# A change to a kernel

A Trainium2 kernel in raw Bass. Each change is traced through the code before it is run; then its result is given, and at the end why.

## The inputs

From the reference program:

~~~python
D_MODEL = 1024
BATCH = 1
SEQ = 256
DEPTH = 2
N_MIXERS = 2
N_DIFF_LAYERS = (DEPTH + 1) // 2
N_SWA_LAYERS = DEPTH // 2
DIFF_HEADS = 8
DIFF_HEAD_DIM = D_MODEL // DIFF_HEADS // 2
DIFF_Q_BLOCK = 128
SWA_Q_HEADS = 16
SWA_KV_HEADS = 4
SWA_GROUP = SWA_Q_HEADS // SWA_KV_HEADS
SWA_HEAD_DIM = D_MODEL // SWA_Q_HEADS
WINDOW = 128
SWA_BLOCK = WINDOW
ROPE_DIM = 64
ROPE_THETA = 10000.0
D_FF = 2816
CONV_WIDTH = 3
PLE_DIM = 256
EPS = 1e-6
DEPTH_2 = 1
HEAD_DIM = 64
DIL_GROUPS = ((128, 1), (512, 4), (2048, 16))
DIL_HEADS_PER_GROUP = 4
N_DIL_HEADS = DIL_HEADS_PER_GROUP * len(DIL_GROUPS)
N_SB_HEADS = 8
DIL_WIDTH = N_DIL_HEADS * HEAD_DIM
DIL_OUT_WIDTH = DIL_HEADS_PER_GROUP * HEAD_DIM
SB_WIDTH = N_SB_HEADS * HEAD_DIM
D_FF_2 = 4 * D_MODEL
BLOCK = 128
RMS_EPS = 1e-6
NEG_INF = -1e30
IN_COLS = 3 * DIL_WIDTH + 3 * SB_WIDTH + 2 * D_MODEL
_drawn_inputs = setup_inputs
def setup_inputs(seed=0):
    out = dict(first_inputs(seed))
    for name, value in second_inputs(seed + 1).items():
        if name != "x":
            out[name + "_2"] = value
    return out
def setup_inputs(seed=0):
    import zlib
    import numpy as np
    out = dict(_drawn_inputs(seed))
    spreads = {}
    factors = {'ple_norm': 5.33,
     'swa_sinks': 8.0,
     'ffn_conv_b': 3.091,
     'norm_mix_g_2': 5.211,
     'b_gate_2': 8.0,
     'norm_mlp_g_2': 3.229,
     'norm_final_g_2': 2.871}
    for name, (base, spread) in spreads.items():
        noise = np.random.default_rng([zlib.crc32(name.encode()), seed]).standard_normal(out[name].shape)
        drawn = base * np.exp(spread * noise) if base else spread * noise
        out[name] = __import__('jax').numpy.asarray(drawn.astype(out[name].dtype))
    for name, factor in factors.items():
        out[name] = (out[name] * factor).astype(out[name].dtype)
    return out
~~~

## The kernel

This version passes the check below. Parts that the changes do not touch are left out, as marked.

~~~python
import math
from contextlib import ExitStack
import numpy as np
import concourse.bass as bass
from concourse import mybir
F32 = mybir.dt.float32
F32R = mybir.dt.float32r
BF16 = mybir.dt.bfloat16
I32 = mybir.dt.int32
ALU = mybir.AluOpType
ACT = mybir.ActivationFunctionType
AX = mybir.AxisListType
P = 128
SEQ = 256
T = SEQ // P
D = 1024
KD = D // P
HALF = 512
HD = 64
# ... lines 20 to 22 left out
UNIT = 2048
# ... lines 24 to 31 left out
N_DIL = 12
SLOPES = [2.0 ** (-8.0 * (n + 1) / N_DIL) for n in range(N_DIL)]
# ... lines 34 to 38 left out
U0 = {}
_n = 0
for _name, _count in STAGES:
    U0[_name] = _n
# ... lines 43 to 55 left out
C_SWA = C_ID + P
C_DIL = C_SWA + 2 * P
C_FREQ = C_DIL + 3 * SEQ
C_COLS = C_FREQ + HD // 2
# ... lines 60 to 74 left out
def three_layer_kernel(nc, x, p, positions, attn_norm, ffn_norm, ple_norm, final_norm, diff_w_qkv,
# ... lines 76 to 79 left out
    with ExitStack() as ctx:
        def sb(name, shape, dt=F32):
            return ctx.enter_context(nc.sbuf_tensor(name, shape, dt))
        def sem(name):
            return ctx.enter_context(nc.semaphore(name))
# ... lines 85 to 88 left out
        xn = sb("xn", [P, T, D])
        xs = sb("xs", [P, KD, 2, SEQ], F32R)
        ohi = sb("ohi", [P, KD, SEQ], F32R)
        olo = sb("olo", [P, KD, SEQ], F32R)
# ... lines 93 to 95 left out
        tab = sb("tab", [P, C_COLS])
# ... lines 97 to 113 left out
        ps = ctx.enter_context(nc.psum_tensor("ps", [P, 8, HALF], F32))
        ident = tab[:, C_ID:C_ID + P]
        xhi, xlo = xs[:, :, 0, :], xs[:, :, 1, :]
        def region(first, size, pattern=None, **kw):
            v = scr[:, first:first + size]
            return v.rearrange(pattern, **kw) if pattern else v
# ... lines 120 to 137 left out
        nmax2 = stat[:, 338:346]
        esum2 = stat[:, 346:354]
        rsum2 = stat[:, 354:362]
# ... lines 141 to 153 left out
        ATd = region(9728, 512, "p (b k c) -> p b k c", b=2, k=2)
        ATs = region(9216, 1024, "p (b k c) -> p b k c", b=2, k=4)
        junk = region(10240, P)
        stg = region(8192, 6 * P, "p (a c) -> p a c", a=6)
        pst = region(8960, 1024, "p (l t c) -> p l t c", l=2, t=2)
        trg = region(4096, 4 * P, "p (a c) -> p a c", a=4)
        lamb = region(4608, 4 * HD, "p (a d) -> p a d", a=4)
        cgv = region(0, 2048, "p (b g c) -> p b g c", b=2, g=2)
        sgl = region(2048, 1024, "p (b c) -> p b c", b=2)
        hid = region(3072, 1024, "p (b c) -> p b c", b=2)
        usc = region(4096, 2048, "p (b g c) -> p b g c", b=2, g=2)
        ulow = region(7168, 1024, "p (g c) -> p g c", g=2)
        ga = pp[:, :, :].rearrange("p t (m c) -> p (t m) c", c=SEQ)
        gb = region(0, 2048, "p (m c) -> p m c", c=SEQ)
        mB = region(2048, 2048, "p (j c) -> p j c", c=HALF)
        qTa = region(2048, 1536, "p (a c) -> p a c", c=SEQ)
        kTa = region(3584, 1536, "p (a c) -> p a c", c=SEQ)
        va = region(5120, 1536, "p (t c) -> p t c", t=T)
        qTb = region(6656, 1024, "p (a c) -> p a c", c=SEQ)
        kTb = region(7680, 1024, "p (a c) -> p a c", c=SEQ)
        vb = region(8704, 1024, "p (t c) -> p t c", t=T)
        sbp = region(0, 512)
        sbm = region(512, 512)
# ... lines 177 to 184 stand in the diff
        gfin = region(6144, D)
        gmid = region(6144, D)
        raw_full = [sem(f"raw_full{s}") for s in range(RAW)]
        first_half = sem("first_half")
        first_lo = sem("first_lo")
        hi_ready = sem("hi_ready")
# ... lines 191 to 238 left out
        t_ready = sem("t_ready")
        t_free = sem("t_free")
        s_ready = sem("s_ready")
        max_ready = sem("max_ready")
        exp_ready = sem("exp_ready")
        mix_ready = sem("mix_ready")
# ... lines 245 to 250 stand in the diff
        on_ready = sem("on_ready")
        sb_hi_ready = sem("sb_hi_ready")
        oT_ready = sem("oT_ready")
        ohi_ready = sem("ohi_ready")
        olo_ready = sem("olo_ready")
        mid_ready = [sem(f"mid_ready{l}") for l in range(2)]
# ... lines 257 to 288 left out
        def rows(w, k0, kk, c0, n):
            return w[k0 * P:(k0 + kk) * P, c0:c0 + n].rearrange("(k p) n -> p k n", p=P)
# ... lines 291 to 294 left out
        for kind, cols in (("qb", 512), ("kb", 512)):
            for j in range(cols // 256):
                IN2.append((kind, j, u, 1))
                u += 1
        for kind in ("qa", "ka"):
            for j in range(3):
                IN2.append((kind, j, u, 1))
# ... lines 302 to 304 left out
        u += 3
        for j in range(8):
            IN2.append(("gl", j, u, 1))
            u += 1
        in2_bank, in2_need, in2_count = [], [], []
        last_use, next_bank, done = {}, 0, 0
# ... lines 311 to 317 stand in the diff
            done += nb
            in2_count.append(done)
            for b in banks:
# ... lines 321 to 327 stand in the diff
        T_ORDER = [f"0{name}{t}" for name in ("q0", "k0") for t in range(T)]
        T_ORDER += ["0A0", "0A1", "0A2", "0q10", "0q11", "0A3", "0k10", "0k11"] + [f"0B{n}" for n in range(4)]
        T_ORDER += [f"1{name}{t}" for name in ("k", "q0") for t in range(T)]
        for s in range(2 * N_A):
            T_ORDER.append(f"1A{s}")
# ... lines 333 to 340 stand in the diff
        S_AT = {"A": 0, "B": 8, "1": 16, "S": 32, "D": 40}
        with nc.Block() as block:
            @block.sync
            def _(sp):
                sp.dma_start(h[:, 0, :], x[0, 0:P, :]).then_inc(h_loaded[0], 16)
                sp.dma_start(stg[0:16, 5, :], attn_norm.rearrange("l (r c) -> (l r) c", c=P)).then_inc(gain0_loaded, 16)
                wq = diff_w_qkv[0]
                sp.dma_start(h[:, 1, :], x[0, P:2 * P, :]).then_inc(h_loaded[1], 16)
                def load_trig():
# ... lines 350 to 353 left out
                    sp.dma_start(tab[:, P:C_COLS], table[:, P:C_COLS]).then_inc(table_loaded, 16)
# ... lines 355 to 425 left out
                for kind, j, u, nb in IN2:
                    c0 = {"qb": c_qb, "kb": c_kb, "vb": c_vb, "qa": c_qa, "ka": c_ka, "va0": c_va,
# ... lines 428 to 456 left out
                sp.dma_start(out[0, 0:P, HALF:D], xn[:, 0, HALF:D]).then_inc(stored, 16)
                sp.wait_ge(out_dve, 1)
                sp.dma_start(out[0, 0:P, 0:HALF], xn[:, 0, 0:HALF]).then_inc(stored, 16)
                sp.wait_ge(out_dve, 2)
                sp.dma_start(out[0, P:2 * P, 0:HALF + HALF // 4], xn[:, 1, 0:HALF + HALF // 4]).then_inc(stored, 16)
                sp.wait_ge(stored, 16 * 2 * T)
            @block.gpsimd
            def _(pool):
                steps = [0]
                def settle(ins):
                    steps[0] += 1
                    ins.then_inc(pool_step, 1)
                    pool.wait_ge(pool_step, steps[0])
# ... lines 470 to 486 left out
                def o_rstd(st, qt):
                    pool.wait_ge(o_read, 8 * st + 4 * qt + 4)
# ... lines 489 to 512 left out
                for s, (pr, qt) in enumerate(SB_BLOCKS):
                    nk = P * (qt + 1)
# ... lines 515 to 530 left out
            def _(act):
                split = [0]
                tcount = [0]
                def split_hi(u, i=None):
# ... lines 535 to 537 left out
                    act.activation(whi[:, u % RING, :], raw[:, u % RAW, :], ACT.Copy).then_inc(hi_ready, 1)
                half = [0]
                def split_half(count=1):
                    for _ in range(count):
                        u, a = split[0], half[0]
                        cols = slice(a * UNIT // 2, (a + 1) * UNIT // 2)
# ... lines 544 to 550 left out
                def ahead(u):
                    if half[0]:
                        split_half()
                    while split[0] < min(u + RING, NU):
                        split_hi(split[0])
                        split[0] += 1
# ... lines 557 to 561 left out
                def copy_T(dst, src, scale=1.0):
                    act.wait_ge(t_ready, tcount[0] + 1)
                    if scale == 1.0:
                        act.activation(dst, src, ACT.Copy).then_inc(t_free, 1)
                    else:
                        act.activation(dst, src, ACT.Copy, scale=scale).then_inc(t_free, 1)
                    tcount[0] += 1
# ... lines 569 to 573 left out
                def preload(n, func):
                    act.activation(warm[:, n:n + 1], nhalf[:, 0:1], func)
                def norm_hi(n, t, hf):
                    for b in (2 * hf, 2 * hf + 1):
                        act.wait_ge(xT_ready, KD * n + 4 * t + b + 1)
                        for k in (2 * b, 2 * b + 1):
                            g = GAIN[n] + k
                            act.activation(xhi[:, k, t * P:(t + 1) * P],
                                           ps[:, 4 + b, (k % 2) * SEQ + t * P:(k % 2) * SEQ + (t + 1) * P],
                                           ACT.Identity, scale=vecT[:, g:g + 1]).then_inc(xhi_ready, 1)
                def norm_sumsq(n, t):
# ... lines 585 to 589 left out
                    act.activation(xn[:, t, :], h[:, t, :], ACT.Square, accum_out=ss[:, c:c + 1]).then_inc(sumsq_ready, 1)
# ... lines 591 to 616 left out
                def gate(l, after):
                    n = 3 + 3 * l
                    def bank(t, hf):
# ... lines 620 to 622 left out
                        act.activation(xn[:, t, hf * HALF:(hf + 1) * HALF], ps[:, 2 * t + hf, :], ACT.Sigmoid,
                                       scale=rstd[:, c:c + 1]).then_inc(gate_ready, 1)
# ... lines 625 to 636 left out
                def ffn(l):
# ... lines 638 to 652 left out
                    def hidden_hi(buf, wait):
                        act.wait_ge(hid_ready[l], wait)
                        act.activation(ohi[:, 2 * buf:2 * buf + 2, :].rearrange("p a c -> p (a c)"), hid[:, buf, :],
                                       ACT.Copy).then_inc(hhi_ready[l], 1)
# ... lines 657 to 687 left out
                def block_exp(b):
                    a = b % 2
                    act.wait_ge(max_ready, b - a + 2)
                    for j in range(2):
                        ins = act.activation(Eb[:, a, j, :], ps[:, 6 + j, a * SEQ:(a + 1) * SEQ], ACT.Exp,
                                             bias=nmax[:, b, j:j + 1], scale=1.0, accum_out=esum[:, b, j:j + 1])
                    ins.then_inc(exp_ready, 1)
                def o_copy0(st, s):
                    qt, i = BLOCKS[s]
                    b = 8 * st + s
                    act.wait_ge(o_ready, b + 1)
                    c = (4 * st + i) * P
                    act.activation(junk, ps[:, OB, 0:P], ACT.Square, scale=rsum[:, b, 0:1],
                                   accum_out=oss[:, st, qt, i:i + 1])
                    act.activation(xn[:, qt, c:c + P], ps[:, OB, 0:P], ACT.Identity, scale=rsum[:, b, 0:1])\
                        .then_inc(o_read, 1)
                first = raw[:, 0, :].rearrange("p (k n) -> p k n", k=4)
                act.dma_start(tab[:, 0:P], table[:, 0:P]).then_inc(ident_loaded, 16)
# ... lines 706 to 709 left out
                def first_hi(u, a, done):
                    cols = slice(a * UNIT // 2, (a + 1) * UNIT // 2)
                    act.wait_ge(raw_full[u], 16)
                    act.activation(whi[:, u, cols], raw[:, u, cols], ACT.Copy).then_inc(done, 1)
# ... lines 714 to 729 left out
                act.activation(lam2, lam2, ACT.Exp).then_inc(lam_exps, 1)
# ... lines 731 to 757 left out
                def o_hi(first, nt, count, qt, scaled):
                    act.wait_ge(oT_ready, count + 1)
                    src = ps[:, TB, 0:nt * P].rearrange("p (a c) -> p a c", c=P)
                    dst = ohi[:, first:first + nt, qt * P:(qt + 1) * P]
                    if scaled:
                        act.activation(dst, src, ACT.Identity, scale=subg).then_inc(ohi_ready, 1)
                    else:
                        act.activation(dst, src, ACT.Copy).then_inc(ohi_ready, 1)
# ... lines 766 to 831 left out
                def swa_exp(s):
                    act.wait_ge(max_ready, S_AT["1"] + s + 1)
                    for j in range(2):
                        ins = act.activation(Eb[:, s % 2, j, :], ps[:, 6 + s % 2, j * SEQ:(j + 1) * SEQ], ACT.Exp,
                                             bias=nmax1[:, s, j:j + 1], scale=1.0, accum_out=esum1[:, s, j:j + 1])
                    ins.then_inc(exp_ready, 1)
                def sink_exp(s):
                    g, qt, r, i = SWA_BLOCKS[s]
                    for j in range(2):
                        hd = 8 * g + 4 * r + i + j
                        ins = act.activation(sinkd[:, s, j:j + 1], sinks[:, hd:hd + 1], ACT.Exp, bias=nmax1[:, s, j:j + 1], scale=1.0)
                    ins.then_inc(sinkexp_ready, 1)
                def swa_hi(s):
                    g, qt, _, i = SWA_BLOCKS[s]
                    m = 4 * g + i // 2
                    act.wait_ge(o_ready, S_AT["1"] + s + 2)
                    act.activation(ohi[:, m:m + 3:2, qt * P:(qt + 1) * P], ps[:, OB, 0:2 * P].rearrange("p (a c) -> p a c", c=P),
                                   ACT.Copy).then_inc(swa_hi_ready, 1)
# ... lines 850 to 885 left out
                for t in range(T):
                    act.wait_ge(hg_ready, t + 1)
                    act.wait_ge(sumsq_ready, 13 + t)
                    act.activation(xn[:, t, :], hg[:, t, :], ACT.Square, accum_out=ssg[:, t:t + 1]).then_inc(sumsqg_ready, 1)
# ... lines 890 to 892 left out
                def sb_sigmoids(s):
                    pr, qt = SB_BLOCKS[s]
                    nk = P * (qt + 1)
                    act.wait_ge(s_ready, S_AT["S"] + s + 1)
                    for buf, sign in ((sbm, -1.0), (sbp, 1.0)):
                        ins = act.activation(buf[:, 0:2 * nk].rearrange("p (j c) -> p j c", j=2), ps[:, 6:8, 0:nk],
                                             ACT.Sigmoid, scale=sign)
                    ins.then_inc(sb_l, 1)
                def sb_copy(s):
                    pr, qt = SB_BLOCKS[s]
                    n = 2 * (qt + 1) * P
                    copy_T(ETs[:, 0:n], ps[:, TB, 0:n])
                def sb_hi(s):
                    pr, qt = SB_BLOCKS[s]
# ... lines 907 to 924 stand in the diff
                        ins = act.activation(v[:, m, :], v[:, m, :], ACT.Sigmoid, bias=vecT[:, c:c + 1], scale=1.0)
                        if m % 2:
                            ins.then_inc(gates_ready, 1)
                MAX2 = 32
                for n in range(3, 5):
                    ahead(IN2[n][2])
                for s in range(9):
                    if s > 1:
                        sb_hi(s - 2)
                    if s:
                        sb_copy(s - 1)
                    if s < 8:
                        sb_sigmoids(s)
# ... lines 938 to 953 stand in the diff
                for j in range(4):
                    if j == 1:
                        gates(ga, 0, range(6, 8))
                    act.wait_ge(merged, j + 1)
                    act.activation(xhi[:, 2 * j:2 * j + 2, :], mB[:, j, :].rearrange("p (a c) -> p a c", c=SEQ), ACT.Copy)\
# ... lines 959 to 968 left out
                def relu_hi(it, i=None):
# ... lines 970 to 972 left out
                    act.activation(rel[:, b, :].rearrange("p (j c) -> p j c", j=2), ps[:, bank:bank + 2, SEQ:2 * SEQ],
                                   ACT.Copy).then_inc(rlow_read, 1)
                    act.wait_ge(sq_ready, at(it + 1, MLP_TURN, i))
                    act.activation(ohi[:, 2 * b:2 * b + 2, :].rearrange("p a c -> p (a c)"), rsq[:, b, :], ACT.Copy)\
# ... lines 977 to 989 left out
                def last_squares(t, c0, c1, n, parts):
                    act.wait_ge(h_ready, 4 * 7 + parts)
                    act.activation(xn[:, t, c0:c1], h[:, t, c0:c1], ACT.Square, accum_out=ssl[:, n:n + 1]).then_inc(sumsq_ready, 1)
                def last_half(t, c0, gains):
                    act.wait_ge(rstd_ready, 17 + t)
                    act.wait_ge(gained, gains)
                    act.activation(xn[:, t, c0:D], pp[:, t, c0:D], ACT.Copy, scale=rstd[:, 16 + t:17 + t]).then_inc(out_act, 1)
# ... lines 997 to 1005 left out
                act.dma_start(out[0, P:2 * P, HALF + q // 2:D], xn[:, 1, HALF + q // 2:D]).then_inc(stored, 16)
            @block.vector
            def _(dve):
                split = [0]
                steps = [0]
                def settle(ins):
                    steps[0] += 1
                    ins.then_inc(dve_step, 1)
                    dve.wait_ge(dve_step, steps[0])
                def split_lo(u, i=None):
                    dve.wait_ge(hi_ready, at(u + 1, TURN, i))
                    dve.tensor_tensor(wlo[:, u % RING, :], raw[:, u % RAW, :], whi[:, u % RING, :].bitcast(F32),
                                      ALU.subtract).then_inc(lo_ready, 1)
                half, halved = [0], [0]
                def split_half(count=1):
                    for _ in range(count):
                        u, a = split[0], half[0]
                        cols = slice(a * UNIT // 2, (a + 1) * UNIT // 2)
# ... lines 1024 to 1038 left out
                def ahead(u):
                    if half[0]:
                        split_half()
                    while split[0] < min(u + RING, NU):
                        split_lo(split[0])
                        split[0] += 1
# ... lines 1045 to 1059 left out
                def residual(name, u, t, hf):
                    res_done(name, u, t, hf)
                    v = h[:, t, hf * HALF:(hf + 1) * HALF]
                    dve.tensor_tensor(v, ps[:, 2 * t + hf, :], v, ALU.add).then_inc(h_ready, 1)
# ... lines 1064 to 1124 left out
                def rope_add(c, t, heads):
                    w = heads * HD
                    dve.wait_ge(rope_read, 2 * c + t + 1)
                    dve.tensor_tensor(rotA[:, t, 0:w], rotA[:, t, 0:w], rotB[:, t, 0:w], ALU.add).then_inc(rope_ready, 1)
# ... lines 1129 to 1133 left out
                def gate(l, t, hf):
                    cols = slice(hf * HALF, (hf + 1) * HALF)
# ... lines 1136 to 1138 left out
                    dve.tensor_tensor(xn[:, t, cols], xn[:, t, cols], pp[:, t, cols], ALU.mult).then_inc(prod_ready, 1)
                    dve.wait_ge(prod_ready, n)
                    dve.tensor_tensor(h[:, t, cols], h[:, t, cols], xn[:, t, cols], ALU.add).then_inc(h_ready, 1)
                def ffn(l):
                    u0 = U0[f"ffn{l}"]
                    def sums(it, gv, i=None):
                        scaled_up = usc[:, it % 2, gv, :].rearrange("p (j c) -> p j c", j=2)
                        dve.wait_ge(low_read[l], at(2 * it + gv + 1, 2 * FFN_TURN, i))
                        dve.tensor_tensor(scaled_up, ps[:, 4 + 2 * gv:6 + 2 * gv, 0:SEQ],
                                          ulow[:, gv, :].rearrange("p (j c) -> p j c", j=2), ALU.add).then_inc(summed[l], 1)
# ... lines 1149 to 1153 left out
                    def taps(it, gv, i=None):
                        buf = it % 2
                        dve.wait_ge(mid_ready[l], at(2 * it + gv + 1, 2 * FFN_TURN, i))
                        for j in range(2):
# ... lines 1158 to 1160 left out
                            dve.scalar_tensor_tensor(v, usc[:, buf, gv, o:o + SEQ - 1], cwT[:, l, 0, m], v,
                                                     ALU.mult, ALU.add).then_inc(tap_done[l], 1)
# ... lines 1163 to 1174 left out
                    def hidden_lo(buf, n):
                        dve.wait_ge(hhi_ready[l], n)
                        dve.tensor_tensor(olo[:, 2 * buf:2 * buf + 2, :].rearrange("p a c -> p (a c)"), hid[:, buf, :],
                                          ohi[:, 2 * buf:2 * buf + 2, :].rearrange("p a c -> p (a c)").bitcast(F32),
                                          ALU.subtract).then_inc(hlo_ready[l], 1)
# ... lines 1180 to 1206 left out
                def pair_max(b):
                    dve.wait_ge(s_ready, b + 2)
                    dve.tensor_reduce(nmax[:, b:b + 2, :], ps[:, 6:8, :].rearrange("p j (b c) -> p b j c", b=2), AX.X, ALU.max,
                                      negate=True).then_inc(max_ready, 2)
                def block_mix(s):
# ... lines 1212 to 1214 left out
                    dve.scalar_tensor_tensor(Ac[:, s % 2, :], Eb[:, s % 2, 1, :], mixc[:, s:s + 1], Eb[:, s % 2, 0, :],
                                             ALU.mult, ALU.add).then_inc(mix_ready, 1)
# ... lines 1217 to 1220 left out
                def o_lo(first, nt, count, qt, scaled):
                    dve.wait_ge(ohi_ready, count + 1)
                    src = ps[:, TB, 0:nt * P].rearrange("p (a c) -> p a c", c=P)
                    dst = olo[:, first:first + nt, qt * P:(qt + 1) * P]
                    hi = ohi[:, first:first + nt, qt * P:(qt + 1) * P].bitcast(F32)
                    if scaled:
                        dve.scalar_tensor_tensor(dst, src, subg, hi, ALU.mult, ALU.subtract).then_inc(olo_ready, 1)
                    else:
                        dve.tensor_tensor(dst, src, hi, ALU.subtract).then_inc(olo_ready, 1)
# ... lines 1230 to 1270 left out
                dve.tensor_reduce(lam2, trg[:, 3, :].rearrange("p (a d) -> p a d", a=2), AX.X, ALU.add).then_inc(lam_sums, 1)
# ... lines 1272 to 1369 left out
                def swa_max(s):
                    g, qt, r, i = SWA_BLOCKS[s]
                    hd = 8 * g + 4 * r + i
                    dve.wait_ge(s_ready, S_AT["1"] + s + 1)
                    sc = ps[:, 6 + s % 2, :].rearrange("p (j c) -> p j c", j=2)
                    settle(dve.tensor_reduce(nmax1[:, s], sc, AX.X, ALU.max, negate=True))
                    dve.tensor_tensor(nmax1[:, s], nmax1[:, s], nsink[:, hd:hd + 2], ALU.min).then_inc(max_ready, 1)
                def swa_scale(s):
                    dve.wait_ge(exp_ready, S_AT["1"] + s + 1)
# ... lines 1379 to 1384 left out
                def swa_lo(s):
# ... lines 1386 to 1388 left out
                    dve.tensor_tensor(olo[:, m:m + 3:2, qt * P:(qt + 1) * P], ps[:, OB, 0:2 * P].rearrange("p (a c) -> p a c", c=P),
                                      ohi[:, m:m + 3:2, qt * P:(qt + 1) * P].bitcast(F32), ALU.subtract).then_inc(o_read, 2)
# ... lines 1391 to 1441 left out
                def in2_evac(n):
                    kind, j, u, nb = IN2[n]
                    bank = in2_bank[n]
                    if nb == 2:
                        w = 256 if kind == "va1" else HALF
                        dst, c0 = (vb, 0) if kind == "vb" else (va, HALF if kind == "va1" else 0)
                        ul = u if kind == "va1" else u + 1
                        for t in range(T):
                            tile_done("in2." + kind, ul, t)
                            dve.tensor_scalar(dst[:, t, c0:c0 + w], ps[:, bank + t, 0:w], rboth[:, t:t + 1], None, ALU.mult)\
                                .then_inc(in2_read, 1)
                        return
                    dve.wait_ge(weights_used, u + 1)
                    dst = {"qa": qTa, "ka": kTa, "qb": qTb, "kb": kTb}[kind] if kind != "gl" else ga if j < 4 else gb
                    row = rBq if kind[0] == "q" else rB
                    dve.tensor_tensor(dst[:, 2 * (j % 4):2 * (j % 4) + 2, :], ps[:, bank, :].rearrange("p (m c) -> p m c", m=2),
                                      row[:, :].unsqueeze(1).broadcast_to([P, 2, SEQ]), ALU.mult).then_inc(in2_read, 1)
                def sb_block(s):
                    pr, qt = SB_BLOCKS[s]
                    nk = P * (qt + 1)
                    dve.wait_ge(sb_sel, 2 * s + 2)
                    for j in range(2):
                        ins = dve.tensor_tensor_scan(sbc[:, j, SEQ - nk:SEQ][:, ::-1], sbm[:, j * nk:(j + 1) * nk][:, ::-1],
                                                     ones[:, 0:nk], 1.0, ALU.mult, ALU.mult)
                    settle(ins)
                    pair = lambda v: v[:, 0:2 * nk].rearrange("p (j c) -> p j c", j=2)
                    dve.tensor_tensor(pair(sba), pair(sbp), sbc[:, :, SEQ - nk + 1:SEQ + 1], ALU.mult).then_inc(mix_ready, 1)
                def sb_lo(s):
                    pr, qt = SB_BLOCKS[s]
                    cols = slice(qt * P, (qt + 1) * P)
                    dve.wait_ge(sb_hi_ready, s + 1)
# ... lines 1473 to 1495 stand in the diff
                    dve.wait_ge(rboth_ready, t + 1)
                in2_evac(0)
                ahead(IN2[2][2])
                dve.wait_ge(rB_ready, 4)
                for n in range(1, 5):
                    ahead(IN2[n][2])
                    in2_evac(n)
                for s in range(9):
                    if s < 8:
                        sb_block(s)
                    ahead(IN2[5 + s][2])
# ... lines 1507 to 1526 stand in the diff
                    dve.wait_ge(gates_ready, j + 1)
                    dve.tensor_tensor(mB[:, j, :], ps[:, j, :], gb[:, 2 * j:2 * j + 2, :].rearrange("p a c -> p (a c)"), ALU.mult)
                def merge_lo(j):
                    dve.wait_ge(mhi_ready, j + 1)
                    dve.tensor_tensor(xlo[:, 2 * j:2 * j + 2, :], mB[:, j, :].rearrange("p (a c) -> p a c", c=SEQ),
                                      xhi[:, 2 * j:2 * j + 2, :].bitcast(F32),
                                      ALU.subtract).then_inc(mlo_ready, 1)
                for j in range(4):
# ... lines 1535 to 1543 left out
                    settle(ins)
                    dve.tensor_tensor(mB[:, j, :], mB[:, j, :], v, ALU.add).then_inc(merged, 1)
# ... lines 1546 to 1554 left out
                def square_lo(it, i=None):
# ... lines 1556 to 1559 left out
                    dve.tensor_tensor(up, ps[:, bank:bank + 2, 0:SEQ], up, ALU.add).then_inc(rsum_ready, 1)
# ... lines 1561 to 1565 left out
                    dve.tensor_tensor(olo[:, 2 * b:2 * b + 2, :].rearrange("p a c -> p (a c)"), rsq[:, b, :],
                                      ohi[:, 2 * b:2 * b + 2, :].rearrange("p a c -> p (a c)").bitcast(F32),
                                      ALU.subtract).then_inc(rlo_ready, 1)
# ... lines 1569 to 1582 left out
                def last_residual(t, bank, c0, c1):
                    v = h[:, t, c0:c1]
                    dve.scalar_tensor_tensor(v, ps[:, bank, 0:c1 - c0], r2[:, t:t + 1], v, ALU.mult, ALU.add).then_inc(h_ready, 1)
                def last_gain(t, c0, c1, parts):
                    dve.wait_ge(h_ready, 4 * 7 + parts)
                    dve.tensor_tensor(pp[:, t, c0:c1], h[:, t, c0:c1], gfin[:, c0:c1], ALU.mult).then_inc(gained, 1)
                def last_half(t, c1, gains):
                    dve.wait_ge(rstd_ready, 17 + t)
                    dve.wait_ge(gained, gains)
                    dve.tensor_scalar(xn[:, t, 0:c1], pp[:, t, 0:c1], rstd[:, 16 + t:17 + t], None, ALU.mult).then_inc(out_dve, 1)
# ... lines 1593 to 1610 left out
            def _(pe):
                tuse = [0]
                def mm(o, l, r, start, stop):
                    return pe.matmul(o, l, r, start=start, stop=stop, skip_group_check=True)
                def slot(ring, u, kk):
                    return ring[:, u % RING, :].rearrange("p (k n) -> p k n", k=kk)
                def tm_half(u, t, hi, lo, kk, bank, start, stop, xwait=None, i=None, k0=0, wait=None):
                    n = UNIT // kk
                    w = min(n, HALF)
                    nb = n // w
# ... lines 1621 to 1640 left out
                def fm_half(u, m, hi, lo, kk, bank, xwait=None, i=None, k0=0, last=1, signal=None, part=None):
# ... lines 1642 to 1655 left out
                def up_high(u, m, bank, part, start, xwait=None):
# ... lines 1657 to 1727 left out
                def t_begin(name):
                    assert T_ORDER[tuse[0]] == name
                    if t_prev[0]:
                        pe.wait_ge(*t_prev[0])
                    tuse[0] += 1
                    t_prev[0] = (t_free, tuse[0])
# ... lines 1734 to 1824 left out
                def scores0(st, s):
                    if st or s:
                        pe.wait_ge(exp_ready, 8 * st + s)
                    for a in range(2):
                        qt, i = BLOCKS[s + a]
                        for j in range(2):
                            rows_ = slice(j * HD, (j + 1) * HD)
# ... lines 1832 to 1853 left out
                def o_T(nt, count, src, final):
                    pe.wait_ge(*t_prev[0])
                    pe.wait_ge(*final)
                    for n in range(nt):
                        ins = pe.transpose(ps[:, TB, n * P:(n + 1) * P], src(n), ident)
                    ins.then_inc(oT_ready, 1)
                    t_prev[0] = (olo_ready, count + 1)
# ... lines 1861 to 1917 left out
                def piece0(n):
# ... lines 1919 to 1924 left out
                    if n == 4:
                        pe.wait_ge(olo_ready, 2)
# ... lines 1927 to 1930 left out
                pe.wait_ge(t_free, T_USE["0k11"] + 1)
# ... lines 1932 to 1949 left out
                wo_rest(0, 1, ((0, lambda: pe.wait_ge(olo_ready, 3)), (2, lambda: o_T0(1, 1)),
                               (4, lambda: pe.wait_ge(olo_ready, 4))))
# ... lines 1952 to 2012 left out
                def piece1(s):
# ... lines 2014 to 2019 left out
                    elif s < 14:
                        if s == 6:
                            pe.wait_ge(pp_ready, 8)
                        if s in (6, 10):
                            pe.wait_ge(o_read, S_AT["1"] + s - 2)
                        wo_piece(1, (0, 1, 4, 5, 2, 3, 6, 7)[s - 6])
                def scores1(s):
                    g, qt, _, i = SWA_BLOCKS[s]
                    if s == 0:
                        pe.wait_ge(t_free, T_USE["1q00"] + 1)
                    if s == 4:
                        pe.wait_ge(t_free, T_USE["1q01"] + 1)
                    if s in (8, 12):
                        pe.wait_ge(t_free, T_USE[f"1q1{s // 4 - 2}"] + 1)
                    pe.wait_ge(exp_ready, S_AT["1"] + s)
                    c = (1 - qt) * P
                    pair = [ps[:, 6 + r, :].rearrange("p (j c) -> p j c", j=2) for r in range(2)]
                    for j in range(2):
                        for r in range(2):
                            rows_ = slice(r * HD, (r + 1) * HD)
# ... lines 2040 to 2051 left out
                def pv1(s):
                    pe.wait_ge(o_read, S_AT["1"] + s)
                    for n in (s, s + 1):
                        g, qt, r, i = SWA_BLOCKS[n]
                        c = (2 * g + r) * HD
                        pe.wait_ge(t_free, T_USE[f"1A{n}"] + 1)
# ... lines 2058 to 2061 left out
                    ins.then_inc(o_ready, 2)
# ... lines 2063 to 2076 left out
                wo_rest(1, 4, ((0, lambda: pe.wait_ge(o_read, S_AT["1"] + 12)),
                               (1, lambda: probs_T1(2 * N_A - 1)),
                               (2, lambda: pv1(2 * N_A - 2)),
                               (4, lambda: pe.wait_ge(o_read, S_AT["1"] + 16))),
# ... lines 2081 to 2083 left out
                def in2(n, between=None):
                    kind, j, u, nb = IN2[n]
                    bank = in2_bank[n]
                    if in2_need[n]:
                        pe.wait_ge(in2_read, in2_need[n])
                    if kind in ("vb", "va0"):
                        for i in range(2):
                            for t in range(T):
                                tm_half(u + i, t, xhi, xlo, 4, bank + t, i == 0, i == 1, k0=4 * i)
                    elif kind == "va1":
                        for t in range(T):
                            tm_half(u, t, xhi, xlo, KD, bank + t, True, True)
                    else:
                        for m in range(2):
                            fm_half(u, m, xhi, xlo, KD, bank)
                            if between and m == 0:
                                between()
                def scores_sb(s):
                    pr, qt = SB_BLOCKS[s]
                    nk = P * (qt + 1)
# ... lines 2104 to 2107 left out
                def weights_T_sb(s):
                    pr, qt = SB_BLOCKS[s]
# ... lines 2110 to 2114 left out
                def pv_sb(s):
                    pr, qt = SB_BLOCKS[s]
                    pe.wait_ge(t_free, T_USE[f"2S{s}"] + 1)
                    pe.wait_ge(o_read, S_AT["S"] + s)
                    for k in range(qt + 1):
                        for j in range(2):
                            c = (2 * pr + j) * HD
                            n = j * (qt + 1) + k
                            ins = mm(ps[j * HD:(j + 1) * HD, OB, 0:P], vb[:, k, c:c + HD], ETs[:, n * P:(n + 1) * P],
                                     k == 0, k == qt)
                    ins.then_inc(o_ready, 1)
# ... lines 2126 to 2135 left out
                for s in range(9):
                    if s:
                        weights_T_sb(s - 1)
                    if 0 < s < 8:
                        scores_sb(s)
                    in2(5 + s, None if s else first_scores)
# ... lines 2142 to 2173 stand in the diff
                    if m % 2 == 0:
                        pe.wait_ge(in2_read, last_use[bank])
                    if c + m == 0:
# ... lines 2177 to 2209 stand in the diff
                    for t in range(T):
                        rows_unit("wout", j, xhi, xlo, t, (mlo_ready, j + 1))
                last_rows(U0["wout"] + 2, xhi, xlo, (4, 6), 7, (2, 4, 6), before=((0, lambda: pe.wait_ge(mlo_ready, 4)),))
                u0 = U0["mlp"]
                def mlp_up(u, it, i=None):
                    up_unit(u, 4 + 2 * (it % 2), False, i)
                def mlp_down(u, it, start, stop, i=None):
                    pe.wait_ge(rlo_ready, at(it + 1, MLP_TURN, i))
                    for t in range(T):
                        tm_half(u, t, ohi, olo, 2, 2 * t, start, stop, None, i, k0=2 * (it % 3))
# ... lines 2220 to 2255 left out
~~~

## The check

Each version is built for the chip and then run in the instruction-level simulator with its race detector on. The run must end, and the outputs must be finite and agree with the reference within bounds. A version can fail by a data race, a semaphore race, a deadlock, NaN or inf, wrong values, a read of memory that it has not written, or a refusal by the build. The simulator fills memory that was never written with NaN and refuses most reads of bytes that still belong to an earlier tile.

## Change 1, to the kernel above

~~~diff
--- before.py
+++ after.py
@@ -177,8 +177,8 @@
         sbc = region(9728, 2 * (SEQ + 1), "p (j c) -> p j c", j=2)
         sba = region(1024, 512)
         ETs = region(1536, 512)
-        dlL = region(6656, 1536, "p (b c) -> p b c", b=2)
-        ETb = region(8192, 768)
+        dlL = region(6656, 3072, "p (b c) -> p b c", b=2)
+        ETb = xn.rearrange("p t c -> p (t c)")[:, 0:1536]
         rel = region(0, 1536, "p (b c) -> p b c", b=3)
         rsq = region(1536, 1536, "p (b c) -> p b c", b=3)
         hg = pp
@@ -245,6 +245,8 @@
         o_ready = sem("o_ready")
         o_read = sem("o_read")
         scaled_e = sem("scaled_e")
+        dil_scaled = sem("dil_scaled")
+        dil_hi_ready = sem("dil_hi_ready")
         swa_hi_ready = sem("swa_hi_ready")
         sinkexp_ready = sem("sinkexp_ready")
         orstd_ready = sem("orstd_ready")
@@ -311,7 +313,7 @@
         for kind, j, u, nb in IN2:
             if nb == 2 and next_bank % 2:
                 next_bank += 1
-            banks = [(next_bank + i) % 4 for i in range(nb)]
+            banks = [j % 3] if kind == "gl" else [(next_bank + i) % 4 for i in range(nb)]
             next_bank += nb
             in2_bank.append(banks[0])
             in2_need.append(max(last_use.get(b, 0) for b in banks))
@@ -321,7 +323,9 @@
                 last_use[b] = done
         in2_at = {f"{kind}{j}": n for n, (kind, j, _, _) in enumerate(IN2)}
         SB_BLOCKS = [(pr, qt) for qt in range(2) for pr in range(4)]
-        DIL_BLOCKS = [(j, qt) for qt in range(2) for j in range(4)]
+        DIL_PAIRS = [(pr, qt) for qt in range(2) for pr in range(2)]
+        DIL_PLACES = [[[(6, 0), (6, P), (6, 2 * P)], [(7, 0), (7, P), (7, 2 * P)]],
+                      [[(6, 0), (6, SEQ), (3, 0)], [(7, 0), (7, SEQ), (3, SEQ)]]]
         BLOCKS = [(qt, i) for qt in range(2) for i in range(4)]
         N_A = 8
         SWA_BLOCKS = [(g, qt, r, 2 * ip) for g in range(2) for qt in range(2) for ip in range(2) for r in range(2)]
@@ -333,8 +337,8 @@
             if s in (5, 7):
                 T_ORDER.append(f"1q1{(s - 5) // 2}")
         T_ORDER += [f"2S{s}" for s in range(8)]
-        for s, (j, qt) in enumerate(DIL_BLOCKS):
-            T_ORDER += [f"2D{s}a", f"2D{s}b"][0:qt + 1]
+        for s, (pr, qt) in enumerate(DIL_PAIRS):
+            T_ORDER += [f"2D{s}{n}" for n in range(qt + 2)]
         T_USE = {name: n for n, name in enumerate(T_ORDER)}
         PP_BANK = ((0, 2), (2, 0))
         TB, OB = 4, 5
@@ -907,18 +911,21 @@
                     act.wait_ge(o_ready, S_AT["S"] + s + 1)
                     act.activation(ohi[:, pr, qt * P:(qt + 1) * P], ps[:, OB, 0:P], ACT.Copy).then_inc(sb_hi_ready, 1)
                 def dil_exp(s):
-                    j, qt = DIL_BLOCKS[s]
+                    pr, qt = DIL_PAIRS[s]
                     n = 3 * (qt + 1) * P
                     act.wait_ge(max_ready, MAX2 + s + 1)
-                    act.activation(dlL[:, s % 2, 0:n], dlL[:, s % 2, 0:n], ACT.Exp, bias=nmax2[:, s:s + 1], scale=1.0,
-                                   accum_out=esum2[:, s:s + 1]).then_inc(exp_ready, 1)
-                def dil_copy(s):
-                    j, qt = DIL_BLOCKS[s]
-                    if qt:
-                        copy_T(ETb[:, 0:HALF], ps[:, TB, :])
-                        copy_T(ETb[:, HALF:HALF + 256], ps[:, TB, 0:256])
-                    else:
-                        copy_T(ETb[:, 0:3 * P], ps[:, TB, 0:3 * P])
+                    for j in range(2):
+                        v = dlL[:, s % 2, j * n:(j + 1) * n]
+                        ins = act.activation(v, v, ACT.Exp, bias=nmax2[:, 2 * s + j:2 * s + j + 1], scale=1.0,
+                                             accum_out=esum2[:, 2 * s + j:2 * s + j + 1])
+                    ins.then_inc(exp_ready, 1)
+                def dil_copy(s, part):
+                    n = min(4, 6 * (DIL_PAIRS[s][1] + 1) - 4 * part) * P
+                    copy_T(ETb[:, part * HALF:part * HALF + n], ps[:, TB, 0:n])
+                def dil_hi(s):
+                    pr, qt = DIL_PAIRS[s]
+                    act.wait_ge(o_ready, S_AT["D"] + s + 1)
+                    act.activation(ohi[:, 4 + pr, qt * P:(qt + 1) * P], ps[:, OB, 0:P], ACT.Copy).then_inc(dil_hi_ready, 1)
                 def gates(v, m0, tiles=range(8)):
                     for m in tiles:
                         c = V_BGATE + m0 + m
@@ -938,16 +945,23 @@
                     ahead(IN2[5 + s][2])
                 sb_hi(7)
                 preload(4, ACT.Exp)
-                for s in range(9):
-                    if s:
-                        dil_copy(s - 1)
-                    if s < 8:
-                        dil_exp(s)
-                    if s == 7:
-                        o_hi(4, 2, 4, 0, False)
-                    ahead(U0["gl2"] + 1 + s)
-                preload(7, ACT.Sigmoid)
-                o_hi(4, 2, 5, 1, False)
+                dil_exp(0)
+                ahead(U0["gl2"] + 1)
+                ahead(U0["gl2"] + 2)
+                for s in range(1, 4):
+                    ahead(U0["gl2"] + 2 * s + 1)
+                    dil_copy(s - 1, 0)
+                    dil_exp(s)
+                    dil_copy(s - 1, 1)
+                    ahead(U0["gl2"] + 2 * s + 2)
+                    if s == 3:
+                        dil_copy(2, 2)
+                        preload(7, ACT.Sigmoid)
+                    dil_hi(s - 1)
+                ahead(U0["gl2"] + 9)
+                for part in range(3):
+                    dil_copy(3, part)
+                dil_hi(3)
                 act.wait_ge(in2_read, in2_count[-1])
                 gates(gb, 8)
                 gates(ga, 0, range(6))
@@ -1473,23 +1487,33 @@
                     dve.tensor_tensor(olo[:, pr, cols], ps[:, OB, 0:P], ohi[:, pr, cols].bitcast(F32), ALU.subtract)\
                         .then_inc(o_read, 1)
                 def dil_max(s):
-                    j, qt = DIL_BLOCKS[s]
+                    pr, qt = DIL_PAIRS[s]
                     nk = P * (qt + 1)
                     dve.wait_ge(s_ready, S_AT["D"] + s + 1)
-                    for g in range(3):
-                        c0 = C_DIL + (g + 1) * SEQ - nk
-                        ins = dve.scalar_tensor_tensor(dlL[:, s % 2, g * nk:(g + 1) * nk], tab[:, c0:c0 + nk], -SLOPES[4 * g + j],
-                                                       ps[:, 6 + g // 2, (g % 2) * nk:(g % 2 + 1) * nk], ALU.mult, ALU.add)
+                    for j in range(2):
+                        for g in range(3):
+                            c0 = C_DIL + (g + 1) * SEQ - nk
+                            bank, c = DIL_PLACES[qt][j][g]
+                            ins = dve.scalar_tensor_tensor(dlL[:, s % 2, (3 * j + g) * nk:(3 * j + g + 1) * nk], tab[:, c0:c0 + nk],
+                                                           -SLOPES[4 * g + 2 * pr + j], ps[:, bank, c:c + nk], ALU.mult, ALU.add)
                     settle(ins)
-                    dve.tensor_reduce(nmax2[:, s:s + 1], dlL[:, s % 2, 0:3 * nk], AX.X, ALU.max, negate=True).then_inc(max_ready, 1)
-                def dil_sum(s):
+                    dve.tensor_reduce(nmax2[:, 2 * s:2 * s + 2], dlL[:, s % 2, 0:6 * nk].rearrange("p (j c) -> p j c", j=2), AX.X,
+                                      ALU.max, negate=True).then_inc(max_ready, 1)
+                def dil_scale(s):
+                    pr, qt = DIL_PAIRS[s]
+                    n = 3 * (qt + 1) * P
                     dve.wait_ge(exp_ready, 32 + s + 1)
-                    settle(dve.reciprocal(rsum2[:, s:s + 1], esum2[:, s:s + 1]))
-                def dil_out(s):
-                    j, qt = DIL_BLOCKS[s]
-                    dve.wait_ge(o_ready, S_AT["D"] + s + 1)
-                    dve.tensor_scalar(xn[:, qt, HALF + j * HD:HALF + (j + 1) * HD], ps[:, OB, 0:HD], rsum2[:, s:s + 1], None,
-                                      ALU.mult).then_inc(o_read, 1)
+                    settle(dve.reciprocal(rsum2[:, 2 * s:2 * s + 2], esum2[:, 2 * s:2 * s + 2]))
+                    for j in range(2):
+                        v = dlL[:, s % 2, j * n:(j + 1) * n]
+                        ins = dve.tensor_scalar(v, v, rsum2[:, 2 * s + j:2 * s + j + 1], None, ALU.mult)
+                    ins.then_inc(dil_scaled, 1)
+                def dil_lo(s):
+                    pr, qt = DIL_PAIRS[s]
+                    cols = slice(qt * P, (qt + 1) * P)
+                    dve.wait_ge(dil_hi_ready, s + 1)
+                    dve.tensor_tensor(olo[:, 4 + pr, cols], ps[:, OB, 0:P], ohi[:, 4 + pr, cols].bitcast(F32), ALU.subtract)\
+                        .then_inc(o_read, 1)
                 settle(dve.tensor_copy(sbc[:, :, SEQ:SEQ + 1], ones[:, 0:2].unsqueeze(2)))
                 ahead(IN2[1][2])
                 for t in range(T):
@@ -1507,20 +1531,18 @@
                     in2_evac(5 + s)
                     if s:
                         sb_lo(s - 1)
-                for s in range(9):
-                    if s < 8:
-                        dil_max(s)
-                        dil_sum(s)
-                    if s == 7:
-                        o_lo(4, 2, 4, 0, False)
-                    if s == 8:
-                        dil_out(7)
-                    ahead(U0["gl2"] + 1 + s)
-                    if 0 < s < 8:
-                        dil_out(s - 1)
-                    if s < 7:
-                        in2_evac(in2_at["gl1"] + s)
-                o_lo(4, 2, 5, 1, False)
+                for s in range(4):
+                    dil_max(s)
+                    ahead(U0["gl2"] + 2 * s + 1)
+                    in2_evac(in2_at["gl1"] + 2 * s)
+                    dil_scale(s)
+                    ahead(U0["gl2"] + 2 * s + 2)
+                    if s < 3:
+                        in2_evac(in2_at["gl1"] + 2 * s + 1)
+                    if s:
+                        dil_lo(s - 1)
+                ahead(U0["gl2"] + 9)
+                dil_lo(3)
                 for j in range(4):
                     if j % 2 == 0:
                         dve.wait_ge(weights_used, U0["sbup"] + j // 2 + 1)
@@ -2142,32 +2164,37 @@
                     if s:
                         pv_sb(s - 1)
                 def scores_dil(s):
-                    j, qt = DIL_BLOCKS[s]
+                    pr, qt = DIL_PAIRS[s]
                     nk = P * (qt + 1)
-                    for g in range(3):
-                        hd = 4 * g + j
-                        r = slice((hd % 2) * HD, (hd % 2 + 1) * HD)
-                        ins = mm(ps[:, 6 + g // 2, (g % 2) * nk:(g % 2 + 1) * nk], qTa[r, hd // 2, qt * P:(qt + 1) * P],
-                                 kTa[r, hd // 2, 0:nk], True, True)
+                    if s:
+                        pe.wait_ge(max_ready, 32 + s)
+                    for n in range(3):
+                        for j in range(2):
+                            g = (n + 2) % 3 if qt and j == 0 else n
+                            rows_ = slice(j * HD, (j + 1) * HD)
+                            bank, c = DIL_PLACES[qt][j][g]
+                            ins = mm(ps[:, bank, c:c + nk], qTa[rows_, 2 * g + pr, qt * P:(qt + 1) * P],
+                                     kTa[rows_, 2 * g + pr, 0:nk], True, True)
                     ins.then_inc(s_ready, 1)
                 def probs_T_dil(s, part):
-                    j, qt = DIL_BLOCKS[s]
-                    n = 3 * (qt + 1)
-                    t_begin(f"2D{s}" + "ab"[part])
-                    pe.wait_ge(exp_ready, 32 + s + 1)
-                    for a in range(4 * part, min(n, 4 * part + 4)):
+                    pr, qt = DIL_PAIRS[s]
+                    t_begin(f"2D{s}{part}")
+                    pe.wait_ge(dil_scaled, s + 1)
+                    for a in range(4 * part, min(6 * (qt + 1), 4 * part + 4)):
                         b = a - 4 * part
                         ins = pe.transpose(ps[:, TB, b * P:(b + 1) * P], dlL[:, s % 2, a * P:(a + 1) * P], ident)
                     ins.then_inc(t_ready, 1)
                 def pv_dil(s):
-                    j, qt = DIL_BLOCKS[s]
-                    pe.wait_ge(t_free, T_USE[f"2D{s}" + "ab"[qt]] + 1)
+                    pr, qt = DIL_PAIRS[s]
+                    pe.wait_ge(t_free, T_USE[f"2D{s}{qt + 1}"] + 1)
                     pe.wait_ge(o_read, S_AT["D"] + s)
                     n = 3 * (qt + 1)
                     for a in range(n):
                         g, k = a // (qt + 1), a % (qt + 1)
-                        c = (4 * g + j) * HD
-                        ins = mm(ps[:, OB, 0:HD], ETb[:, a * P:(a + 1) * P], va[:, k, c:c + HD], a == 0, a == n - 1)
+                        for j in range(2):
+                            c = (4 * g + 2 * pr + j) * HD
+                            ins = mm(ps[j * HD:(j + 1) * HD, OB, 0:P], va[:, k, c:c + HD], ETb[:, (j * n + a) * P:(j * n + a + 1) * P],
+                                     a == 0, a == n - 1)
                     ins.then_inc(o_ready, 1)
                 def sb_up(c, m):
                     bank = 2 * c + m // 2
@@ -2177,33 +2204,27 @@
                         pe.wait_ge(o_read, S_AT["S"] + 8)
                     fm_half(U0["sbup"] + c, m, ohi, olo, 4, bank, last=3)
                 pe.wait_ge(in2_read, in2_count[in2_at["va10"]])
-                def o_T_dil(qt):
-                    o_T(2, 4 + qt, lambda n: xn[:, qt, HALF + n * P:HALF + (n + 1) * P], (o_read, S_AT["D"] + 4 * qt + 4))
-                for s in range(8):
+                for s in range(4):
+                    two = s > 0 and DIL_PAIRS[s - 1][1] == 0
+                    scores_dil(s)
+                    n = in2_at["gl1"] + 2 * s
+                    in2(n, (lambda: probs_T_dil(s - 1, 0)) if s else None)
                     if s:
-                        probs_T_dil(s - 1, 0)
-                    scores_dil(s)
-                    if s and DIL_BLOCKS[s - 1][1]:
                         probs_T_dil(s - 1, 1)
-                    if s < 7:
-                        in2(in2_at["gl1"] + s)
+                    if s < 3:
+                        in2(n + 1, (lambda: pv_dil(s - 1)) if two else None)
                     else:
                         sb_up(0, 0)
+                        probs_T_dil(2, 2)
                         sb_up(0, 1)
-                        o_T_dil(0)
-                        sb_up(0, 2)
-                        sb_up(0, 3)
-                    if s:
-                        pv_dil(s - 1)
-                probs_T_dil(7, 0)
-                sb_up(1, 0)
-                probs_T_dil(7, 1)
-                sb_up(1, 1)
-                pv_dil(7)
-                sb_up(1, 2)
-                o_T_dil(1)
-                sb_up(1, 3)
-                pe.wait_ge(olo_ready, 6)
+                        pv_dil(2)
+                for part in range(3):
+                    probs_T_dil(3, part)
+                    sb_up(*((0, 2), (0, 3), (1, 0))[part])
+                pv_dil(3)
+                for m in range(1, 4):
+                    sb_up(1, m)
+                pe.wait_ge(o_read, S_AT["D"] + 4)
                 for m in range(8):
                     fm_half(U0["dilup"], m, ohi, olo, 2, 4 + m // 2, k0=4, last=7, signal=dilup_done if m in (1, 3, 5) else None)
                 for j in range(2):
~~~

### Trace

1. The diff in order.
- `dlL` grows to `scr` columns 6656 to 9728 (2 × 1536); `ETb` moves to `xn`, flat columns 0 to 1536.
- Semaphores `dil_scaled` and `dil_hi_ready` are new.
- IN2: `gl` tiles take PSUM bank `j % 3`.
- `DIL_BLOCKS` (8) becomes `DIL_PAIRS` (4); `DIL_PLACES` puts scores in banks 6, 7 and, for qt=1, 3.
- `T_ORDER`: `qt + 2` uses of bank TB=4 per pair.
- ACT: `dil_exp` does two heads, `dil_copy` works by part, `dil_hi` writes `ohi`, and the loop is rewritten around `ahead`.
- DVE: `dil_max`, `dil_scale`, `dil_lo` and a new loop; the two `o_lo` calls are gone.
- PE: scores, transposes and P·V by pairs; `sb_up` is interleaved; `o_T_dil` is gone; the final wait is `o_read, S_AT["D"] + 4`.

2. `dlL` covers `qTb` (6656 to 7680), `kTb` (to 8704) and `vb` (to 9728), and stops where `sbc` starts. Could `dil_max(1)` overwrite `vb` under `pv_sb(7)`? It writes 8192 to 8960 and waits `s_ready, S_AT["D"] + 2`, raised by a matmul issued after `pv_sb(7)`. The Trainium skill's TensorE page states that matmuls start and complete in program order, so `vb` is free by then. Slot reuse: `dil_max(2)` rewrites slot 0, which was read by transposes of pair 0. Those precede `scores_dil(2)` on PE, so its `s_ready` covers them.

3. `ETb` in `xn` is a single buffer. Does a copy for pair s overtake `pv_dil(s-1)`? ACT runs `dil_hi(s-1)`, waiting `o_ready, S_AT["D"] + s`, before `dil_copy(s, 0)` of the next trip. That covers the reads. The old path already wrote `xn` columns from HALF up in this phase; some other users of the low columns are in lines left out. Sizes: qt=0 copies 4+2 blocks, qt=1 copies 4+4+4 = 1536 columns, which fits.

4. Banks. `gl0..gl7` take 0,1,2,0,1,2,0,1. `in2_need` still uses `last_use` per bank, so `gl3` waits for `gl0`, and so on. Bank 3 is last used by `va1`; PE waits `in2_count[in2_at["va10"]]` before the loop, so scores for pair 2 may enter it. `sb_up(1, 2)` enters bank 3 after `pv_dil(3)`, whose transposes wait `dil_scaled` 4, after `dil_max(3)` has read it. No conflict there.

5. Counts. `max_ready` runs 33 to 36, `exp_ready` 33 to 36, `o_ready` and `o_read` 41 to 44. `scores_dil(s)` waits `max_ready, 32 + s`, so pair s-1's scores were read. `esum2` and `nmax2` have 8 columns and the indices reach 7. `T_ORDER` gives D00 D01 D10 D11 D20 D21 D22 D30 D31 D32, the order of the `t_begin` calls on PE.

6. First trip with the weight ring. `ahead(u)` splits up to unit `u + RING - 1`. ACT writes `whi[:, u % RING, :]`, so the newest unit takes the slot of unit u-1, which PE must have finished. The wait inside `split_hi` is in lines 535 to 537, left out, but the slot index alone requires it. Trip s=0: ACT does `dil_exp(0)`, `ahead(+1)`, `ahead(+2)` (unit +1 is `gl1`). PE does `scores_dil(0)`, `gl1`, `gl2`, needing nothing later from ACT. It advances.

7. Middle trip, s=2. PE: `scores_dil(2)`, half of `gl5`, D10, the other half, D11, half of `gl6`, `pv_dil(1)`, the other half. ACT: `ahead(+5)` needs `gl4` done, then D10's copy, `dil_exp(2)`, D11's copy, `ahead(+6)` needing `gl5`, `dil_hi(1)`. `gl5` finishes before D11 on PE. DVE: `dil_max(2)`, `ahead(+5)`, evacuate `gl5`, `dil_scale(2)`, `ahead(+6)`, evacuate `gl6`, `dil_lo(1)`. No cycle here.

8. Trip s=3. PE: `scores_dil(3)`, `gl7` with D20 inside, D21, `sb_up(0, 0)`, D22, `sb_up(0, 1)`, `pv_dil(2)`. ACT: `ahead(+7)` needs `gl6`; D20's copy; `dil_exp(3)`; D21's copy; `ahead(+8)` needs `gl7`, done before D21; D22's copy; `dil_hi(2)`. This closes too.

9. The tail. ACT's next lines are `ahead(U0["gl2"] + 9)` and only then `for part in range(3): dil_copy(3, part)`. Which unit must be finished for `ahead(+9)`? It adds one unit, `U0["gl2"] + 8 + RING`, whose slot holds `U0["gl2"] + 8`. The `gl` kind has eight units, +0 to +7 (`for j in range(8)`, `u += 1`). PE next consumes `sbup`, so unit +8 is `U0["sbup"]`, c=0. The `STAGES` table is left out, but the ring is consumed in this order, and `ahead(U0["gl2"] + 1 + s)` at old s=7 matched `sb_up(0, ...)`.

10. When is that unit finished? `fm_half(U0["sbup"] + c, m, ohi, olo, 4, bank, last=3)`: its last read of the slot is `sb_up(0, 3)`, and `last=3` marks it. PE's tail is D30, `sb_up(0, 2)`, D31, `sb_up(0, 3)`, D32, `sb_up(1, 0)`. `probs_T_dil(3, 1)` begins with `t_begin`, which waits `t_prev = (t_free, tuse)`, that is, for the copy of D30. That copy is `dil_copy(3, 0)` on ACT.

11. The cycle: ACT waits in `ahead(+9)` for `sb_up(0, 3)`; `sb_up(0, 3)` stands behind D31 on PE; D31 waits `t_free` for `dil_copy(3, 0)`; that copy stands behind `ahead(+9)` on ACT. Could an earlier call have split the unit already? The largest earlier is `ahead(+8)`, reaching `+7 + RING`, one short. Could another engine raise `t_free` here? The copies of 2D3 are only in `dil_copy`. Could NU cap the loop? The `dilup`, `wout` and `mlp` units follow, so a cap would need a ring holding them all. The old order did `dil_copy(7)`, both halves, before its `ahead(+9)`, and PE issued all of c=0 before `probs_T_dil(7, 0)`; neither edge of the cycle existed.

12. DVE adds nothing that frees it: it too waits in `ahead(U0["gl2"] + 9)` for ACT's `hi_ready`. The removed `o_T` took `olo_ready` 5 and 6 along with its waits, and `dilup` now waits `o_read` 44, so that part is consistent, though it is never reached.

13. Weighing: memory, banks and counts close where the lines are printed. The circular wait of steps 9 to 11 follows from program order on two in-order queues and holds on every schedule. The forecast is that the run stops at the D31 transpose, with ACT held at the weight slot of `sbup` unit 0.

Verdict before the run: it deadlocks (chance of passing: 5 in 100).

### Result

The version failed with a data race.

~~~text
PsumBankConflict: PSUM bank conflict (core 0): PE WRITE(ps) and the earlier PE WRITE(ps) both use PSUM bank 3, partitions 0-31, and nothing orders them: the earlier instruction is PE instruction #4273 and engine PE is only synchronized with PE instructions through #4218. PSUM collision: two Tensor Engine matmuls from different row tiles (stationary operands at SBUF partitions 0 and 64, tiling mode 64x128) write the same PSUM bank quadrant (partitions 0-127 and 0-127) without ordering. The PE array runs different row tiles of one tiling mode concurrently; on trn2 this is NRT error 1004 (PSUM_COLLISION) at 4 or more fp32 columns per matmul and silently wrong sums at 1-2 columns.
Prior Instruction I-9379 :  PE Matmult wait:S[max_ready]>=34 out=[dt.float32@ps_set+1536:[[4096, 128], [1, 256]]] in=[dt.float32@scr_set+4608:[[10368, 64], [1, 256]], dt.float32@scr_set+3200:[[10368, 64], [1, 128]]] start_tensor_calc=True stop_tensor_calc=True tile_size=(64, 128) tile_position=(0, 0) 
Current Instruction I-9384 :  PE Matmult out=[dt.float32@ps_set+1792:[[4096, 128], [1, 256]]] in=[dt.float32@scr_set+668160:[[10368, 64], [1, 256]], dt.float32@scr_set+666752:[[10368, 64], [1, 128]]] start_tensor_calc=True stop_tensor_calc=True tile_size=(64, 128) tile_position=(64, 0)  update:S[s_ready]++1
~~~

## Trying a fix

The message names two PE writes to PSUM bank 3 with no order between them. I-9379 waits `max_ready` 34, so it belongs to `scores_dil(2)`: output offset 1536 (bank 3, column 0), row tile 0. I-9384 writes offset 1792 (column 256) from row tile 64 and raises `s_ready`. `DIL_PLACES[1]` gives `(3, 0)` to head 0 and `(3, SEQ)` to head 1; the rotation of `g` only makes them first and last of six matmuls. Issue distance is no wait. Step 4 checked bank 3 only against other users. All eight banks have users, so a PE wait between the two writes keeps the layout. Pair 3 needs it too; across pairs `max_ready` orders them. The cycle of step 11 would likely follow, so ACT's `ahead` moves behind the copies.

~~~diff
--- before.py
+++ after.py
@@ -248,4 +248,5 @@
         dil_scaled = sem("dil_scaled")
         dil_hi_ready = sem("dil_hi_ready")
+        dil_top = sem("dil_top")
         swa_hi_ready = sem("swa_hi_ready")
         sinkexp_ready = sem("sinkexp_ready")
@@ -959,7 +960,7 @@
                         preload(7, ACT.Sigmoid)
                     dil_hi(s - 1)
-                ahead(U0["gl2"] + 9)
                 for part in range(3):
                     dil_copy(3, part)
+                ahead(U0["gl2"] + 9)
                 dil_hi(3)
                 act.wait_ge(in2_read, in2_count[-1])
@@ -2174,6 +2175,10 @@
                             rows_ = slice(j * HD, (j + 1) * HD)
                             bank, c = DIL_PLACES[qt][j][g]
+                            if bank == 3 and j:
+                                pe.wait_ge(dil_top, s - 1)
                             ins = mm(ps[:, bank, c:c + nk], qTa[rows_, 2 * g + pr, qt * P:(qt + 1) * P],
                                      kTa[rows_, 2 * g + pr, 0:nk], True, True)
+                            if bank == 3 and j == 0:
+                                ins.then_inc(dil_top, 1)
                     ins.then_inc(s_ready, 1)
                 def probs_T_dil(s, part):
~~~

Head 0's bank 3 matmul raises `dil_top` on completion, and head 1's waits for 1 in pair 2 and 2 in pair 3, so the two row tiles no longer overlap. With the copies of pair 3 ahead of `ahead(U0["gl2"] + 9)`, D31 and `sb_up(0, 3)` can proceed and release the slot. The risks are one more semaphore, and a conflict over `xn` in left-out lines that the early stop hid. A pass is likely. Chance of passing: 83 in 100.

The patched version passed the check.

The run confirms that the three hunks together pass, though not on a chip. The `dil_top` wait cures the collision: head 1's bank 3 write starts only after head 0's has completed, in both qt=1 pairs. Moving ACT's `ahead(U0["gl2"] + 9)` behind the copies places that split after D32's copy.

## Why change 1 failed

The rule comes from the Trainium skill's PSUM page: different row tiles may not access one bank at the same time, and software must order them.

Before the change each block held one head j, and `hd % 2` with `hd = 4 * g + j` is the parity of j for every g, so a block's scores came from a single row tile. The next block's scores stood behind `probs_T_dil(s - 1, 0)` and its `exp_ready` wait. Banks 6 and 7 still serve one j each.

Overlap on a chip would collide. Whether these two writes overlap, with four matmuls between them and in-order starts, was not run.

The trace in hindsight. Step 4 went wrong. It followed bank 3 through `va1`, `gl` and `sb_up(1, 2)` and ended "No conflict there". It never set the two bank-3 entries of `DIL_PLACES` beside `rows_ = slice(j * HD, (j + 1) * HD)`. Step 2's program-order statement does not settle this: by the same TensorE page, matmuls of different row groups run concurrently. Listing the six (j, bank) pairs for qt=1 would have shown bank 3 under both j. Step 13's claim that banks close fails with it.

The deadlock of steps 9 to 11 was never reached, because the race at pair 2 stopped the check first. The printed program order supports it as a likely second fault, but the wait for the weight slot, on which it rests, stands in lines 535 to 537, which are left out. The patched version removes that cycle by putting all three copies of pair 3 before `ahead(U0["gl2"] + 9)`, but no run had the race cured and the old order kept. It could not be the first failure, since pair 2's scores come before that tail, so the forecast in step 13, a stop at the D31 transpose, was wrong.

To carry over. When a change places matmul outputs in PSUM banks, list for each bank the start partition of the stationary operands. Writes from two different row tiles of one tiling mode into one bank and quadrant need a completion wait, direct or through another engine, or an explicit drain between them, even in disjoint columns.
